# A change to a kernel

A Trainium2 kernel in raw Bass. Each change is traced through the code before it is run; then its result is given, and at the end why.

## The inputs

From the reference program:

~~~python
D_MODEL = 1024
BATCH = 1
SEQ = 512
DEPTH = 2
CHUNK = 64
N_META = 16
EPS = 1e-6
NEG = -1e30
D_FF = 2816
MIX_A = D_MODEL // 2
CONV_W = 3
B_HEADS = 8
B_KV_HEADS = 2
B_GROUP = B_HEADS // B_KV_HEADS
B_HEAD_DIM = 64
WINDOW = 128
WINDOW_CHUNKS = WINDOW // CHUNK
N_BUCKETS = 32
MAX_DIST = 128
POOL_WIDTH = D_MODEL // 2
POOL_GROUPS = 4
POOL_GROUP_DIM = POOL_WIDTH // POOL_GROUPS
POOL_WINDOWS = (2, 4, 8, 16)
M_HEADS = 4
M_HEAD_DIM = 128
M_WIDTH = M_HEADS * M_HEAD_DIM
N_EVEN = (DEPTH + 1) // 2
N_ODD = DEPTH // 2
EV_IN = 3 * MIX_A + B_HEADS * B_HEAD_DIM + 2 * B_KV_HEADS * B_HEAD_DIM
EV_CAT = MIX_A + B_HEADS * B_HEAD_DIM
OD_IN = POOL_WIDTH + 4 * M_WIDTH + 2 * M_HEADS
OD_CAT = POOL_WIDTH + M_WIDTH
kernel_name = 'hybrid_conv_swa_pool_mlstm_macaron'
_drawn_inputs = setup_inputs
def setup_inputs(seed: int = 0) -> dict:
    key = jax.random.key(seed)
    ks = jax.random.split(key, 17)
    f32 = jnp.float32
    def nrm(k, shape, s):
        return jax.random.normal(k, shape, f32) * s
    x = nrm(ks[0], (BATCH, SEQ, D_MODEL), 1.0)
    meta_tokens = nrm(ks[1], (N_META, D_MODEL), 1.0)
    rel_bias = nrm(ks[2], (N_BUCKETS, B_HEADS), 0.3)
    norm_gains = 1.0 + nrm(ks[3], (DEPTH, 3, D_MODEL), 0.02)
    final_norm = 1.0 + nrm(ks[4], (D_MODEL,), 0.02)
    ffn_w_gate = nrm(ks[5], (DEPTH, 2, D_MODEL, D_FF), D_MODEL ** -0.5)
    ffn_w_up = nrm(ks[6], (DEPTH, 2, D_MODEL, D_FF), D_MODEL ** -0.5)
    ffn_w_down = nrm(ks[7], (DEPTH, 2, D_FF, D_MODEL), D_FF ** -0.5)
    ev_w_in = nrm(ks[8], (N_EVEN, D_MODEL, EV_IN), D_MODEL ** -0.5)
    ev_conv_w = nrm(ks[9], (N_EVEN, CONV_W, MIX_A), CONV_W ** -0.5)
    ev_sinks = nrm(ks[10], (N_EVEN, B_HEADS), 0.5)
    ev_w_out = nrm(ks[11], (N_EVEN, EV_CAT, D_MODEL), EV_CAT ** -0.5)
    od_w_in = nrm(ks[12], (N_ODD, D_MODEL, OD_IN), D_MODEL ** -0.5)
    f_bias = jnp.broadcast_to(jnp.linspace(3.0, 6.0, M_HEADS, dtype=f32), (N_ODD, M_HEADS))
    od_b_gates = jnp.concatenate([jnp.zeros((N_ODD, M_HEADS), f32), f_bias], axis=-1) \
        + nrm(ks[13], (N_ODD, 2 * M_HEADS), 0.1)
    od_pool_w = nrm(ks[14], (N_ODD, POOL_GROUPS, POOL_GROUP_DIM, POOL_GROUP_DIM), POOL_GROUP_DIM ** -0.5)
    od_pool_scale = 0.5 + nrm(ks[15], (N_ODD, POOL_WIDTH), 0.05)
    od_w_out = nrm(ks[16], (N_ODD, OD_CAT, D_MODEL), OD_CAT ** -0.5)
    return {'x': x, 'meta_tokens': meta_tokens, 'rel_bias': rel_bias, 'norm_gains': norm_gains,
            'final_norm': final_norm, 'ffn_w_gate': ffn_w_gate, 'ffn_w_up': ffn_w_up, 'ffn_w_down': ffn_w_down,
            'ev_w_in': ev_w_in, 'ev_conv_w': ev_conv_w, 'ev_sinks': ev_sinks, 'ev_w_out': ev_w_out,
            'od_w_in': od_w_in, 'od_b_gates': od_b_gates, 'od_pool_w': od_pool_w,
            'od_pool_scale': od_pool_scale, 'od_w_out': od_w_out}
def setup_inputs(seed=0):
    import zlib
    import numpy as np
    out = dict(_drawn_inputs(seed))
    spreads = {}
    factors = {'final_norm': 2.871, 'ev_sinks': 8.0, 'od_pool_scale': 3.196}
    for name, (base, spread) in spreads.items():
        noise = np.random.default_rng([zlib.crc32(name.encode()), seed]).standard_normal(out[name].shape)
        drawn = base * np.exp(spread * noise) if base else spread * noise
        out[name] = __import__('jax').numpy.asarray(drawn.astype(out[name].dtype))
    for name, factor in factors.items():
        out[name] = (out[name] * factor).astype(out[name].dtype)
    return out
~~~

## The kernel

This version passes the check below. Parts that the changes do not touch are left out, as marked.

~~~python
import concourse.bass as bass
from concourse import mybir
from contextlib import ExitStack
F32 = mybir.dt.float32
F32R = mybir.dt.float32r
ALU = mybir.AluOpType
ACT = mybir.ActivationFunctionType
AX = mybir.AxisListType
P = 128
D_MODEL = 1024
D_FF = 2816
N_META = 16
# ... lines 13 to 16 left out
KT = D_MODEL // P
FT = D_FF // P
HALF = L // 2
BACK = 256
FRONT = L - BACK
RING = 4
CW = 8 * P
CHUNKS_UP = 2 * FT
# ... lines 25 to 54 left out
for _q in range(4):
    for _p in range(3):
        _first = len(JOBS)
        if (_q, _p) != (0, 0):
            JOBS += [(_q, _p, "up", _j) for _j in range(PASS_F[_p] // 2)]
# ... lines 60 to 159 left out
def tiles_before(tile, slot=None):
    slot = acc_slot(tile) if slot is None else slot
    return max([u + 1 for u in range(tile) if acc_slot(u) == slot], default=0)
HD = 64
TABLE = 320
REL0 = 191
KEYS = 208
GROUPS = [(None, 0)] + [(b, hh) for b in range(4) for hh in range(2)]
MH = 4
MC = 4
M_SCALE = float(P) ** -0.5
POOL_WINDOWS = (2, 4, 8, 16)
OD_ORDER = [("gates", 0), ("q", 0), ("q", 1), ("k", 0), ("v", 0), ("k", 1), ("v", 1), ("p", 0), ("p", 1),
            ("k", 2), ("v", 2), ("q", 2), ("k", 3), ("v", 3), ("q", 3), ("p", 2), ("p", 3),
            ("o", 0), ("o", 1), ("o", 2), ("o", 3)]
# ... lines 175 to 180 stand in the diff
def head_slot_keys(b):
    if b is None:
        return N_META, 0, 0
    if b == 0:
        return N_META, P, N_META
    return N_META, 3 * HD, N_META + HD * (2 * b - 1)
def trunk(nc, x_dram, gains, w_gu, w_dn, ev_in, ev_out, od_in, od_out, conv_w, sinks, rel_bias, gate_b, pool_w,
          pool_scale, ident_in, onehot_in, causal_in, sel_in, out):
    table_dram = nc.dram_tensor("bias_table", [P, 8, TABLE], F32, kind="Internal").ap()
    with ExitStack() as ctx:
        def sb(name, shape, dt=F32):
            return ctx.enter_context(nc.sbuf_tensor(name, shape, dt))
        def sem(name):
            return ctx.enter_context(nc.semaphore(name))
        x = sb("x", [P, KT, L])
# ... lines 196 to 203 left out
        rms = sb("rms", [P, L])
        gate = sb("gate", [P, L])
        ss = sb("ss", [P, L])
# ... lines 207 to 210 left out
        sq = sb("sq", [P, L])
        up = sb("up", [P, L])
# ... lines 213 to 217 left out
        ones = sb("ones", [P, P])
        ident = sb("ident", [P, P])
# ... lines 220 to 243 left out
        def arena(base, end):
            at = [base]
            def place(name, shape, dt=F32):
# ... lines 247 to 249 left out
                t = nc.alloc_sbuf_tensor_at(name, shape, dt, offset=at[0])
                at[0] += (size + 31) // 32 * 32
                assert at[0] <= end, name
# ... lines 253 to 304 left out
        cols = sb("cols", [P, 12, MH])
# ... lines 306 to 310 left out
        gates, f_abs, gates_low = sq, ss, up
        pool_u, pool_d = gate, (up[:, :], spare[:, 2, 0:L])
        o_sig, y_mem = ss, sq
        psum = ctx.enter_context(nc.psum_tensor("psum", [P, 8, 512], F32))
        x_in = [sem(f"x_in{j}") for j in range(KT)]
        gains_in, table_in, const_in = sem("gains_in"), sem("table_in"), sem("const_in")
        half_in, half_high, half_low = sem("half_in"), sem("half_high"), sem("half_low")
        raw_in = [sem(f"raw_in{j}") for j in range(RING + 1)]
        table_out, bias_in, odd_in, stored = sem("table_out"), sem("bias_in"), sem("odd_in"), sem("stored")
        ones_set = sem("ones_set")
        table_done, table_ready = sem("table_done"), sem("table_ready")
        wh_ready, wl_ready, chunk_done = sem("wh_ready"), sem("wl_ready"), sem("chunk_done")
        acc_free = sem("acc_free")
        xh_ready, xl_ready = sem("xh_ready"), sem("xl_ready")
        sq_ready, ss_ready, ss_zero, up_squares = sem("sq_ready"), sem("ss_ready"), sem("ss_zero"), sem("up_squares")
        ss_high, ss_low = sem("ss_high"), sem("ss_low")
        stat_done, root_ready, rms_ready = sem("stat_done"), sem("root_ready"), sem("rms_ready")
# ... lines 328 to 333 stand in the diff
        s_done, s_used, top_ready, exp_ready = sem("s_done"), sem("s_used"), sem("top_ready"), sem("exp_ready")
        probs_ready, pt_done, pt_ready = sem("probs_ready"), sem("pt_done"), sem("pt_ready")
        pv_done, at_h, at_l = sem("pv_done"), sem("at_h"), sem("at_l")
        z_ready, conv_ready, cv_h, cv_l = sem("z_ready"), sem("conv_ready"), sem("cv_h"), sem("cv_l")
        gates_ready, softplus_ready, rows_ready, rowexp_ready = sem("gates_ready"), sem("softplus_ready"), sem("rows_ready"), sem("rowexp_ready")
        cols_done, cols_ready = sem("cols_done"), sem("cols_ready")
        rows_zero, rows_high, rows_low, sel_ready = sem("rows_zero"), sem("rows_high"), sem("rows_low"), sem("sel_ready")
        tok_done, tok_ready, kw_ready = sem("tok_done"), sem("tok_ready"), sem("kw_ready")
        spread_done, darg_ready, decay_ready, qw_ready = sem("spread_done"), sem("darg_ready"), sem("decay_ready"), sem("qw_ready")
        h_turned, v_ones, vmeta_ready, kv_done = sem("h_turned"), sem("v_ones"), sem("vmeta_ready"), sem("kv_done")
        sd_ready, state_ready, num_done, outcome, h_ready = sem("sd_ready"), sem("state_ready"), sem("num_done"), sem("outcome"), sem("h_ready")
        pool_ready, pool_done, po_h, po_l = sem("pool_ready"), sem("pool_done"), sem("po_h"), sem("po_l")
        sig_ready, yd_ready, yd_h, yd_l = sem("sig_ready"), sem("yd_ready"), sem("yd_h"), sem("yd_l")
        a11_high, s3_high, s2_high = sem("a11_high"), sem("s3_high"), sem("s2_high")
        s1_high, s4_high, a22_high = sem("s1_high"), sem("s4_high"), sem("a22_high")
        s3_added, s1_added, s2_sum, s4_sum = sem("s3_added"), sem("s1_added"), sem("s2_sum"), sem("s4_sum")
# ... lines 350 to 371 left out
        def width(real):
            return BACK if real else HALF
        def std_product(f):
            return up2 if f == STD_F - 1 else up[:, :]
# ... lines 376 to 383 left out
        def back(slot, part):
            return psum[:, 2 * slot + 1, BACK * part:BACK * (part + 1)]
# ... lines 386 to 388 left out
            return ss_parts[:, part, :]
        def gain(v, m):
            return g_sb[:, bass.ds(KT * v + m, 1)]
        def quarter(t, slot, g):
            if is_down(g):
                return t[:, slot, :].rearrange("p (s c) -> p s c", s=2)[:, :, 0:reach(g) * P]
            return t[:, slot, :]
        def raw_quarter(kind, g):
            return quarter(raw, raw_slot(kind, g), g)
        def weights_of(q, g, i, k):
            _, p, _, d = JOBS[g]
            if is_down(g):
                c0 = (PASS_F0[p] + reach(g) * k) * P
                return w_dn[q * KT + 2 * d + 4 * i:q * KT + 2 * d + 4 * i + 2, :, c0:c0 + reach(g) * P].rearrange("s p c -> p s c")
            at = q * CHUNKS_UP + 2 * group_f(g)[i]
# ... lines 404 to 409 stand in the diff
            return xs, m
        def folded(f, j, part, real):
            return hf[:, j, HIDDEN_AT[f], part, 0:width(real)]
        def unfolded(f, j, real):
            return hw[:, j, HIDDEN_AT[f], 1, 0:width(real)]
        def real_from(name):
            return name == "od_out" or name[:4] == "ffn3"
        def store(queue, first, count, a, b):
            dst = out[first:first + count, :, a - N_META:b - N_META].rearrange("m p t -> p m t")
            queue.dma_start(dst, x[:, first:first + count, a:b]).then_inc(stored, 16)
        @block.sync
        def _(sp):
            def freed(key):
                before = RAW_BEFORE[key]
                if before is None:
# ... lines 425 to 441 left out
            def load(n, src, cols=CW):
                slot = n % RING
                freed(n)
                sp.dma_start(raw[:, slot, 0:cols], src).then_inc(raw_in[slot], 16)
# ... lines 446 to 508 left out
            for dst, src in ((ident[:, :], ident_in), (sink_sb[:, :], sinks), (conv_sb[:, :], conv_w),
# ... lines 510 to 546 left out
            a, b = ENDS[0]
            sp.wait_ge(out_ready, 4)
# ... lines 549 to 551 left out
            sp.wait_ge(out_ready, 6)
            store(sp, 6, 2, a, b)
            a, b = ENDS[1]
            for first, count, ready in ((0, 2, 2), (2, 2, 4), (6, 2, 6)):
                sp.wait_ge(out_ready, 6 + ready)
# ... lines 557 to 559 left out
        def _(act):
# ... lines 561 to 575 left out
            def warm(function):
                at = warmed[0]
                warmed[0] += 1
                act.wait_ge(ones_set, 1)
                act.activation(root_warm[:, at:at + 1], ones[:, 0:1], function)
# ... lines 581 to 635 left out
            def split_x(v, m, to):
                parts_of, at = to(m)
                act.activation(parts_of[:, at, 0, :], x[:, m, :], ACT.Copy, scale=gain(v, m)).then_inc(xh_ready, 1)
            def gained(v, m, real):
                at = B11 if m < 4 else B21
                act.activation(ff[:, at:at + 2, m % 4, 0:width(real)], halves(x[:, m, :], real), ACT.Copy,
                               scale=gain(v, m)).then_inc(xg_ready, 1)
            def first_forms(q, j, real):
# ... lines 644 to 646 left out
                act.activation(ff[:, T2, j, 0:w], ff[:, T1, j, 0:w], ACT.Copy, scale=-1.0).then_inc(t1_negative, 1)
# ... lines 648 to 651 left out
            def square(v, i, m, real=False):
# ... lines 653 to 655 left out
                act.activation(sq[:, lo:L], x[:, m, lo:L], ACT.Square).then_inc(sq_ready, 1)
            def high_sum(v):
                act.wait_ge(ss_ready, KT * (v + 1))
                act.activation(ss_part(0), ss[:, :], ACT.Copy).then_inc(ss_high, 1)
            def root(v, real=False):
                act.wait_ge(stat_done, v + 1)
                act.activation(two(rms[:, :], real), acc(3, real), ACT.Sqrt, scale=1.0 / D_MODEL,
                               bias=eps_sb[:, 0:1]).then_inc(root_ready, 1)
            def pair_root(v, real):
                act.wait_ge(stat_done, v + 1)
                for h in range(2):
                    last = act.activation(halves(rms, real)[:, h, :], psum[:, 4 * h + 3, 0:width(real)], ACT.Sqrt,
                                          scale=1.0 / D_MODEL, bias=eps_sb[:, 0:1])
                last.then_inc(root_ready, 1)
# ... lines 670 to 691 left out
            def p7_copy(n, real):
                to = halves((up2 if n % 2 else gate2), real)[:, 1, :]
                act.wait_ge(p7_done, n + 1)
                act.activation(to, psum[:, 4 * (n % 2) + 3, 0:width(real)], ACT.Copy, scale=-1.0).then_inc(p7_out, 1)
            def u_negative(n, real):
                to = halves((up2 if n % 2 else gate2), real)[:, 0, :]
                act.wait_ge(p6_done, n + 1)
                act.activation(to, psum[:, 4 * (n % 2) + 2, 0:width(real)], ACT.Copy, scale=-1.0).then_inc(u_out, 1)
            def hidden_high(g, real, b):
# ... lines 701 to 705 left out
                else:
                    act.wait_ge(a_out, 2 * g + 2)
                    act.activation(hs[:, k, 0, lo:L], up[:, lo:L], ACT.Copy).then_inc(hidden_highs, 1)
            def fold_a_highs(g, real):
                j = JOBS[g][3]
                act.wait_ge(a_out, 2 * g + 2)
                act.activation(folded(B11, j, 0, real), halves(up, real)[:, 0, :], ACT.Copy)
# ... lines 713 to 991 left out
            def down(q, p):
# ... lines 993 to 998 left out
                if last:
                    warm(ACT.Sqrt)
                for i in range(KT):
# ... lines 1002 to 1005 left out
                    if x_next and i == 7:
                        warm(ACT.Sqrt)
                    if not real:
                        act.wait_ge(chunk_done, n + 2 * i + 2)
                        act.wait_ge(acc_free, t + i)
                        act.activation(spare[:, 2, 0:BACK], back(i % 4, 1), ACT.Copy).then_inc(down_back, 1)
# ... lines 1012 to 1019 left out
                    elif last and i < KT - 1:
# ... lines 1021 to 1023 left out
                        act.activation(xm, xm, ACT.Copy, scale=gain(6, i)).then_inc(x_gained, 1)
# ... lines 1025 to 1048 left out
            def out_tiles(name, q):
                n, t, g, real = CHUNK[name], TILE[name], ENTERED[q], real_from(name)
                for i in range(KT):
                    if i == 7:
                        warm(ACT.Sqrt)
# ... lines 1054 to 1086 left out
            warm(ACT.Sqrt)
            act.wait_ge(ss_zero, 1)
            for m in range(KT):
                if m >= 2:
                    act.wait_ge(ss_ready, m - 1)
                act.activation((sq, up)[m % 2][:, :], x[:, m, :], ACT.Square).then_inc(sq_ready, 1)
# ... lines 1093 to 1198 left out
            for s in range(OD_TILES):
                next_high(CHUNK["od_in"] + s)
                if s == 1:
# ... lines 1202 to 1206 left out
                    act.activation(f, f, ACT.Exp, scale=-1.0).then_inc(act_step, 1)
                    act.wait_ge(act_step, 2)
                    act.activation(f, f, ACT.Ln, bias=1.0).then_inc(softplus_ready, 1)
                if s == 5:
                    act.wait_ge(rows_ready, 1)
                    for c in range(MC):
                        t0 = N_META + P * c
                        last = act.activation(r_w[:, t0:t0 + P], r_m[:, t0:t0 + P], ACT.Exp, scale=-1.0,
# ... lines 1215 to 1219 left out
                    act.activation(r_b[:, N_META:L], r_b[:, N_META:L], ACT.Exp, scale=-1.0).then_inc(rowexp_ready, 1)
                    act.wait_ge(rows_zero, 1)
                    act.activation(row_parts[0:MH, 0, :], r_m[:, N_META:L], ACT.Copy, scale=-1.0)
# ... lines 1223 to 1244 left out
                if s in POOL_SLOT:
                    g = POOL_SLOT.index(s)
                    act.wait_ge(pool_done, g + 1)
                    act.activation(hs[:, g, 0, N_META:L], psum[:, POOL_BANK[g], :], ACT.Copy,
                                   scale=pools_sb[:, g:g + 1]).then_inc(po_h, 1)
                if s >= 17:
                    h = s - 17
                    act.wait_ge(acc_free, TILE["od_in"] + s + 1)
                    act.activation(o_sig[:, N_META:L], o_sig[:, N_META:L], ACT.Sigmoid).then_inc(sig_ready, 1)
                    act.wait_ge(yd_ready, h + 1)
                    act.activation(hs[:, 4 + h, 0, N_META:L], y_mem[:, N_META:L], ACT.Copy).then_inc(yd_h, 1)
            out_tiles("od_out", 3)
            groups(3)
            down(3, 2)
            for h, (a, b) in enumerate(ENDS):
# ... lines 1260 to 1269 stand in the diff
        def _(pool):
            steps = [0]
            def link(ins):
                steps[0] += 1
                ins.then_inc(pool_step, 1)
                pool.wait_ge(pool_step, steps[0])
            def clear_ss(v):
                if v:
                    pool.wait_ge(stat_done, v)
                pool.memset(ss[:, :], 0.0).then_inc(ss_zero, 1)
                pool.wait_ge(ss_zero, v + 1)
            def accumulate_s3(g):
                slot = raw_slot("s3", g)
                pool.wait_ge(raw_in[slot], RAW_COUNT["s3", g])
                pool.dma_start(landing("s3", g), weights_of(JOBS[g][0], g, 1, 0), accum_op=ALU.add).then_inc(s3_added, 16)
# ... lines 1285 to 1322 left out
            for s in range(OD_TILES):
# ... lines 1324 to 1327 left out
                if s in A2_SLOT:
# ... lines 1329 to 1331 left out
                    for c in range(3):
                        pool.tensor_scalar(k_w[:, c, :], k_tok[:, c, :], cols[:, 4 + c, h:h + 1], None, ALU.mult)
                    pool.tensor_scalar(k_w[0:N_META, 3, :], k_tok[0:N_META, 3, :], cols[0:N_META, 7, h:h + 1],
                                       None, ALU.mult).then_inc(kw_ready, 1)
                if OD_ORDER[s][0] == "p":
                    g = OD_ORDER[s][1]
                    w = POOL_WINDOWS[g]
                    pool.wait_ge(acc_free, TILE["od_in"] + s + 1)
                    src, lo = pool_u[:, :], 1
                    for r in range(g + 1):
                        dst = spare[:, r % 2, 0:L]
                        link(pool.tensor_tensor(dst[:, lo:L], src[:, lo:L], src[:, lo - (1 << r):L - (1 << r)], ALU.add))
                        src, lo = dst, lo + (2 << r)
                    if g >= 2:
                        pool.wait_ge(pool_done, g - 1)
                    d = pool_d[g % 2]
                    link(pool.tensor_scalar(d[:, N_META:L], src[:, N_META:L], 1.0 / w, None, ALU.mult))
                    pool.tensor_tensor(d[:, N_META:L], d[:, N_META:L], pool_u[:, N_META:L],
                                       ALU.subtract).then_inc(pool_ready, 1)
            pool.wait_ge(yd_l, 4)
            clear_ss(5)
# ... lines 1353 to 1359 stand in the diff
        def _(dve):
            steps = [0]
            def link(ins):
                steps[0] += 1
                ins.then_inc(dve_step, 1)
                dve.wait_ge(dve_step, steps[0])
            def low(n):
                slot = n % RING
                dve.wait_ge(wh_ready, n + 1)
                for name in ENTRY.values():
                    if n == CHUNK[name] + 2:
                        dve.wait_ge(p5_done, 2 * groups_before_chunk(n))
                w = chunk_cols(n)
                dve.tensor_tensor(wl[:, slot, 0:w], raw[:, slot, 0:w], f32(wh[:, ring_high(n), 0:w]), ALU.subtract).then_inc(wl_ready, 1)
            def low_gates(n):
# ... lines 1375 to 1429 left out
            def add_square(v, i, real=False):
                lo = N_META if real else 0
                dve.wait_ge(sq_ready, i + (KT * v + 1))
                dve.tensor_tensor(ss[:, lo:L], ss[:, lo:L], sq[:, lo:L], ALU.add).then_inc(ss_ready, 1)
                dve.wait_ge(ss_ready, i + (KT * v + 1))
            def low_sum(v):
                dve.wait_ge(ss_high, SPLIT[v] + 1)
                dve.tensor_tensor(ss_part(1), ss[:, :], f32(ss_part(0)), ALU.subtract).then_inc(ss_low, 1)
            def low_x(v, m, to):
                dve.wait_ge(xh_ready, m + (KT * SPLIT[v] + 1))
                parts_of, at = to(m)
                dve.scalar_tensor_tensor(out=parts_of[:, at, 1, :], in0=x[:, m, :], scalar=gain(v, m),
                                         in1=f32(parts_of[:, at, 0, :]), op0=ALU.mult, op1=ALU.subtract).then_inc(xl_ready, 1)
# ... lines 1443 to 1478 left out
            def norm(v, real=False):
                dve.wait_ge(root_ready, v + 1)
                lo = N_META if real else 0
                dve.reciprocal(rms[:, lo:L], rms[:, lo:L]).then_inc(rms_ready, 1)
                dve.wait_ge(rms_ready, v + 1)
            def scaled(dst, slot, real=False):
                return dve.tensor_tensor(dst, acc(slot, real), two(rms[:, :], real), ALU.mult)
# ... lines 1486 to 1490 left out
            def down_residual(m, slot):
                downs[0] += 1
                dve.scalar_tensor_tensor(out=gate[:, 0:FRONT], in0=front(slot), scalar=0.5, in1=rms[:, 0:FRONT],
                                         op0=ALU.mult, op1=ALU.mult)
                dve.wait_ge(down_back, downs[0])
                link(dve.tensor_tensor(gate[:, FRONT:L], back(slot, 0), spare[:, 2, 0:BACK], ALU.add))
                link(dve.scalar_tensor_tensor(out=gate[:, FRONT:L], in0=gate[:, FRONT:L], scalar=0.5, in1=rms[:, FRONT:L],
                                              op0=ALU.mult, op1=ALU.mult))
                return dve.tensor_tensor(x[:, m, :], x[:, m, :], gate[:, :], ALU.add)
            def real_residual(m, slot):
                link(dve.scalar_tensor_tensor(out=gate[:, N_META:L], in0=acc(slot, True), scalar=0.5, in1=rms[:, N_META:L],
# ... lines 1502 to 1505 left out
            def c22(n, real):
# ... lines 1507 to 1509 left out
                if leads(g):
                    u = halves((up2 if n % 2 else gate2), real)[:, 0, :]
                    bank = psum[:, 4 * (n % 2) + 1, 0:width(real)]
                    dve.wait_ge(u_out, n + 1)
                    dve.wait_ge(p5_done, n + 1)
                    link(dve.tensor_tensor(bank, bank, u, ALU.subtract))
# ... lines 1516 to 1523 left out
            def gate_a_out(g, real):
                dve.wait_ge(p3_done, 2 * g + 1)
                dve.tensor_tensor(halves(gate, real), rows_a(0, real), halves(rms, real), ALU.mult).then_inc(a_out, 1)
            rooted = {}
            def gate_a_root(g, real):
                lo = N_META if real else 0
                dve.wait_ge(silu_done, 2 * ups_before(g) + 1)
                dve.tensor_tensor(gate[:, lo:L], gate[:, lo:L], rms[:, lo:L], ALU.mult).then_inc(dve_step, 1)
                steps[0] += 1
                rooted["a", g] = steps[0]
            def up_a_out(g, real):
                dve.wait_ge(p3_done, 2 * g + 2)
                if folds(g):
                    dve.wait_ge(dve_step, rooted["a", g])
                    dve.scalar_tensor_tensor(out=halves(up, real), in0=rows_a(4, real), scalar=0.5, in1=halves(gate, real),
                                             op0=ALU.mult, op1=ALU.mult).then_inc(a_out, 1)
                else:
                    dve.wait_ge(silu_done, 2 * ups_before(g) + 1)
                    dve.tensor_tensor(halves(up, real), rows_a(4, real), halves(gate, real), ALU.mult).then_inc(a_out, 1)
            def gate_b_scale(g, real):
                lo = N_META if real else 0
                dve.wait_ge(c21_out, 2 * g + 1)
                dve.tensor_tensor(gate2[:, lo:L], gate2[:, lo:L], rms[:, lo:L], ALU.mult).then_inc(b_scaled, 1)
            def gate_b_root(g, real):
                lo = N_META if real else 0
                dve.wait_ge(silu_done, 2 * ups_before(g) + 2)
                dve.tensor_tensor(gate2[:, lo:L], gate2[:, lo:L], rms[:, lo:L], ALU.mult).then_inc(dve_step, 1)
# ... lines 1551 to 1570 left out
            def hidden_low(g, real, b):
# ... lines 1572 to 1577 left out
                else:
                    dve.wait_ge(hidden_highs, count + 1)
                    source = up
                dve.tensor_tensor(hs[:, k, 1, lo:L], source[:, lo:L], f32(hs[:, k, 0, lo:L]), ALU.subtract).then_inc(hl_ready, 1)
            def fold_first(g, real):
                j = JOBS[g][3]
                dve.wait_ge(a_out, 2 * g + 2)
                dve.tensor_tensor(unfolded(T1, j, real), halves(up, real)[:, 0, :], halves(up, real)[:, 1, :],
                                  ALU.subtract).then_inc(fold_summed, 1)
            def fold_a_lows(g, real):
                j = JOBS[g][3]
                dve.wait_ge(fold_high, 2 * turned_before(g) + 1)
                dve.tensor_tensor(folded(B11, j, 1, real), halves(up, real)[:, 0, :], f32(folded(B11, j, 0, real)), ALU.subtract)
                dve.tensor_tensor(folded(T1, j, 1, real), unfolded(T1, j, real), f32(folded(T1, j, 0, real)),
                                  ALU.subtract).then_inc(fold_low, 1)
            def fold_others(g, real):
                j, count = JOBS[g][3], 4 * turned_before(g)
                dve.wait_ge(b_up, ups_before(g) + 1)
                dve.tensor_tensor(unfolded(T3, j, real), halves(up2, real)[:, 1, :], halves(up, real)[:, 1, :],
                                  ALU.subtract).then_inc(fold_summed, 1)
                dve.wait_ge(fold_summed, count + 2)
                dve.scalar_tensor_tensor(out=unfolded(T2, j, real), in0=unfolded(T3, j, real), scalar=-1.0,
                                         in1=halves(up, real)[:, 0, :], op0=ALU.mult, op1=ALU.subtract).then_inc(fold_summed, 1)
# ... lines 1601 to 1952 left out
            dve.memset(ones[:, :], 1.0).then_inc(ones_set, 1)
            dve.wait_ge(ones_set, 1)
            dve.tensor_copy(ones_r[:, :], ones[:, :]).then_inc(ones_set, 1)
# ... lines 1956 to 1967 left out
            for m in range(KT):
                dve.wait_ge(sq_ready, m + 1)
                dve.tensor_tensor(ss[:, :], ss[:, :], (sq, up)[m % 2][:, :], ALU.add).then_inc(ss_ready, 1)
# ... lines 1971 to 2022 left out
            def softmax_scores(i):
# ... lines 2024 to 2046 left out
                link(dve.tensor_reduce(tp, pr, AX.X, ALU.max))
                link(dve.tensor_tensor(tp, tp, sk, ALU.max))
                link(dve.tensor_scalar(tp, tp, -1.0, None, ALU.mult))
                dve.tensor_tensor(sink_e[0:nq, i % 3, 0:nh], sk, tp, ALU.add).then_inc(top_ready, 1)
            def softmax_probs(i):
# ... lines 2052 to 2056 left out
                link(dve.tensor_tensor(tt, tt, sink_e[0:nq, i % 3, 0:nh], ALU.add))
                link(dve.reciprocal(tt, tt))
# ... lines 2059 to 2072 left out
            def conv_taps(j):
                dve.wait_ge(z_ready, j + 1)
                y = conv_x[:, :]
                link(dve.tensor_scalar(y, zbuf[:, 0:L], conv_sb[:, 3 * j:3 * j + 1], None, ALU.mult))
                for tap in (1, 2):
                    link(dve.scalar_tensor_tensor(out=y, in0=zbuf[:, tap:tap + L], scalar=conv_sb[:, 3 * j + tap:3 * j + tap + 1],
# ... lines 2079 to 2088 left out
            for s in range(EV_TILES):
# ... lines 2090 to 2104 left out
                if s == 4:
                    dve.wait_ge(bias_in, 48)
                    for e in range(8):
                        dve.tensor_scalar(bias_n[:, e, 0:N_META], ones[:, 0:N_META], rb_far[:, e:e + 1], None, ALU.mult)
                    dve.memset(bias_n[0:HD, :, KEYS - HD:KEYS], NEG)
                    dve.memset(bias_n[HD:P, :, N_META:N_META + HD], NEG)
                    link(dve.memset(bias_0[0:HD, :, N_META + HD:N_META + P], NEG))
# ... lines 2112 to 2119 left out
            def gate_biases():
                link(dve.scalar_tensor_tensor(out=gates[0:36, :], in0=gates[0:36, :], scalar=gateb_sb[0:36, 0:1],
                                              in1=gates_low[0:36, :], op0=ALU.add, op1=ALU.add))
                dve.tensor_scalar(m_prev[:, 0:1], ones[0:MH, 0:1], 0.0, None, ALU.mult).then_inc(gates_ready, 1)
            gate_spans = [(0, N_META)] + [(N_META + P * c, P) for c in range(MC)]
            def forget_sums():
                dve.wait_ge(softplus_ready, 1)
                link(dve.scalar_tensor_tensor(out=r_m[:, :], in0=gates[32:36, :], scalar=0.0, in1=f_abs[32:36, :],
                                              op0=ALU.min, op1=ALU.subtract))
                for t0, w in gate_spans:
                    last = dve.tensor_tensor_scan(r_b[:, t0:t0 + w], ones[0:MH, 0:w], r_m[:, t0:t0 + w], 0.0, ALU.mult, ALU.add)
                link(last)
                link(dve.tensor_tensor(r_a, gates[0:MH, :], r_b[:, :], ALU.subtract))
            def running_max(first, end_span):
                for c in range(first, end_span):
                    t0, w = gate_spans[c]
                    link(dve.tensor_tensor_scan(r_m[:, t0:t0 + w], r_a[:, t0:t0 + w], r_a[:, t0:t0 + w],
# ... lines 2137 to 2139 left out
                    link(dve.tensor_tensor(m_prev[:, c + 1:c + 2], r_b[:, end:end + 1], r_m[:, end:end + 1], ALU.add))
                if end_span == len(gate_spans):
                    dve.tensor_tensor(r_b[:, :], r_b[:, :], r_m[:, :], ALU.add).then_inc(rows_ready, 1)
            def decay_args(h):
                dve.wait_ge(spread_done, h + 1)
                dve.wait_ge(cols_ready, 3)
                for c in range(MC):
                    last = dve.scalar_tensor_tensor(out=decay[:, c, :], in0=psum[:, 5, P * c:P * (c + 1)],
                                                    scalar=cols[:, c, h:h + 1], in1=causal[:, :], op0=ALU.add, op1=ALU.add)
# ... lines 2149 to 2153 left out
            def scores_and_states(h):
# ... lines 2155 to 2160 left out
                kv = [psum[:, bank, at:at + P + 1] for bank in (6, 7) for at in (0, 256)]
                link(dve.tensor_copy(state[:, 0, :], kv[0]))
                for c in range(1, MC):
                    ins = dve.scalar_tensor_tensor(out=state[:, c, :], in0=state[:, c - 1, :], scalar=dec[:, c - 1:c],
                                                   in1=kv[c], op0=ALU.mult, op1=ALU.add)
                    if c < MC - 1:
                        link(ins)
                ins.then_inc(state_ready, 1)
            def memory_out(h):
                dve.wait_ge(outcome, 2 * h + 1)
                link(dve.tensor_tensor(den[:, :], den[:, :], cols[:, 8:8 + MC, h], ALU.max))
                link(dve.reciprocal(den[:, :], den[:, :]))
# ... lines 2173 to 2178 left out
            for s in range(OD_TILES):
# ... lines 2180 to 2183 left out
                if s == 0:
                    dve.tensor_tensor(two(gates_low[0:36, :]), psum[64:100, 2 * slot:2 * slot + 2, 0:HALF],
                                      two(rms[64:100, :]), ALU.mult)
                    dve.tensor_tensor(two(gates[0:36, :]), psum[0:36, 2 * slot:2 * slot + 2, 0:HALF], two(rms[0:36, :]),
                                      ALU.mult).then_inc(acc_free, 1)
                    dve.wait_ge(acc_free, t + 1)
                elif kind in "kvq":
                    if g >= 2:
                        dve.wait_ge(kv_done, g - 1)
                    if kind == "q":
                        dve.tensor_tensor(mqT[:, g % 2, :], acc(slot, True), rms[:, N_META:L], ALU.mult).then_inc(acc_free, 1)
# ... lines 2195 to 2220 left out
                if s == COLS_SLOT:
                    dve.wait_ge(odd_in, 48)
                    dve.wait_ge(cols_done, 1)
                    flat = cols[:, :, :].rearrange("p c h -> p (c h)")
# ... lines 2225 to 2237 left out
                                             in1=f32(hs[:, g, 0, N_META:L]), op0=ALU.mult, op1=ALU.subtract).then_inc(po_l, 1)
                if s >= 17:
                    h = s - 17
                    dve.wait_ge(sig_ready, h + 1)
                    dve.wait_ge(outcome, 2 * h + 2)
                    dve.tensor_tensor(y_mem[:, N_META:L], o_sig[:, N_META:L], h_mem[:, h, :], ALU.mult).then_inc(yd_ready, 1)
                    dve.wait_ge(yd_h, h + 1)
                    dve.tensor_tensor(hs[:, 4 + h, 1, N_META:L], y_mem[:, N_META:L], f32(hs[:, 4 + h, 0, N_META:L]),
                                      ALU.subtract).then_inc(yd_l, 1)
            out_tiles("od_out", 3)
            groups(3)
            down(3, 2)
            def last_residual(h):
                a, b = ENDS[h]
                dve.wait_ge(end_done, h + 1)
# ... lines 2253 to 2281 stand in the diff
        @block.tensor
        def _(pe):
            def passes(outs, slot, col, both, k, start, stop, beside=False, at=None):
                w = slice(col * P, (col + 1) * P)
                at = k if at is None else at
                high, low = wh[:, 3 + slot, w], wl[:, slot, w]
                steps = ((high, 0), (high, 1)) if beside else ((high, 0), (high, 1), (low, 0))
                for p, (weights, part) in enumerate(steps):
                    for dst, tok in outs:
                        last = pe.matmul(dst, weights, both[:, at, part, tok],
                                         start=start and p == 0, stop=stop and p == len(steps) - 1)
                return last
            def ffn_passes(acc_at, slot, col, both, k, start, stop):
                w = slice(col * P, (col + 1) * P)
                a, b = front(acc_at), slice(FRONT, L)
# ... lines 2297 to 2302 left out
            def from_x(n, tile, v=None, real=False, first=False, between=None, wide=False, beside=False, both=late):
# ... lines 2304 to 2309 left out
                for k in range(KT):
# ... lines 2311 to 2316 left out
                    parts_of, at = both(k)
                    last = passes(outs, n % RING, k, parts_of, k, k == 0, k == KT - 1, beside, at)
                last.then_inc(chunk_done, 1)
            def sums(v, slot, real=False):
# ... lines 2321 to 2325 left out
                last.then_inc(stat_done, 1)
# ... lines 2327 to 2329 left out
            def pair_sums(v, real):
# ... lines 2331 to 2334 left out
                lo, w = (N_META, BACK) if real else (0, HALF)
                for h in range(2):
                    last = pe.matmul(psum[:, 4 * h + 3, 0:w], ones[:, :], ss[:, lo + w * h:lo + w * (h + 1)], start=True, stop=True)
                last.then_inc(stat_done, 1)
            def product(g, kind, s, x_form, bank, start, real, q=None, js=None):
# ... lines 2340 to 2342 left out
                for j in range(count) if js is None else js:
# ... lines 2344 to 2352 left out
                    cols = slice(512 * s + P * j, 512 * s + P * (j + 1))
                    pe.matmul(psum[:, bank, 0:w], wh[:, slot, cols], high_x, start=start and j == 0, stop=False,
                              skip_group_check=True)
                    pe.matmul(psum[:, bank, 0:w], wh[:, slot, cols], low_x, start=False, stop=False, skip_group_check=True)
                    last = pe.matmul(psum[:, bank, 0:w], left[:, left_slot, cols], high_x, start=False, stop=j == count - 1,
# ... lines 2358 to 2376 left out
            def p7(n, real, q=None, js=None):
# ... lines 2378 to 2380 left out
                if enters(g) and JOBS[g][0]:
                    pe.wait_ge(root_ready, V_FFN[JOBS[g][0]] + 1)
# ... lines 2383 to 2695 left out
            for _ in range(10):
                pe.matmul(psum[:, 7, 0:P], ones[:, :], ones[:, :], start=True, stop=True)
            for c in range(2 * STD_F):
                free(c)
                if c == 3:
                    pe.wait_ge(root_ready, 1)
# ... lines 2702 to 2708 left out
            def v_transposes():
                pe.wait_ge(acc_free, TILE["ev_in"] + 6)
                pe.wait_ge(far_ready, 1)
                for b in range(4):
                    t0 = N_META + P * b
                    pe.transpose(psum[:, 6, P * b:P * (b + 1)], vT[:, t0:t0 + P], ident[:, :])
                for b in range(3):
                    pe.transpose(psum[0:80, 7, P * b:P * (b + 1)], far_src[:, b, :], ident[:, :])
                pe.transpose(psum[0:N_META, 7, 3 * P:4 * P], vT[:, 0:N_META], ident[:, :]).then_inc(vt_done, 1)
            def scores(i):
# ... lines 2719 to 2732 left out
                for e in (0, 2, 1, 3):
# ... lines 2734 to 2736 left out
                    at = 256 * (e % 2)
                    last = pe.matmul(psum[:, 4 + half, at:at + (N_META + P if b == 0 else KEYS)],
                                     qT[rows, tile, N_META + P * b:N_META + P * (b + 1)], keys, start=True, stop=True)
                last.then_inc(s_done, 1)
            def transpose_probs(i):
# ... lines 2742 to 2747 left out
                if b is None:
                    for e in range(8):
                        last = pe.transpose(psum[0:N_META, 7, N_META * e:N_META * (e + 1)],
                                            probs[0:N_META, i % 3, N_META * e:N_META * (e + 1)], ident[0:N_META, 0:N_META])
# ... lines 2752 to 2755 left out
                for e in range(4):
                    pr = probs[:, i % 3, e * nk:(e + 1) * nk]
                    pe.transpose(psum[0:far, 7, P * e:P * (e + 1)], pr[:, 0:far], ident[:, :])
                    last = pe.transpose(psum[:, 6, P * e:P * (e + 1)], pr[:, far:nk], ident[:, :])
# ... lines 2760 to 2785 left out
            for s in range(EV_TILES):
                t = TILE["ev_in"] + s
                free(t)
                if s == 3:
                    pe.wait_ge(root_ready, 2)
# ... lines 2791 to 2811 left out
            def turn_columns():
                pe.wait_ge(rowexp_ready, 1)
                pe.wait_ge(acc_free, TILE["od_in"] + 4)
                for c in range(MC):
                    t0 = N_META + P * c
                    pe.transpose(psum[:, 5, MH * c:MH * (c + 1)], r_a[:, t0:t0 + P], ident[0:MH, 0:MH])
                    if c < 3:
                        pe.transpose(psum[:, 5, MH * (4 + c):MH * (5 + c)], r_ws[:, t0:t0 + P], ident[0:MH, 0:MH])
                    pe.transpose(psum[:, 5, MH * (8 + c):MH * (9 + c)], r_b[:, t0:t0 + P], ident[0:MH, 0:MH])
                pe.transpose(psum[0:N_META, 5, MH * 7:MH * 8], r_ws[:, 0:N_META], ident[0:MH, 0:MH]).then_inc(cols_done, 1)
            def token_major(h):
# ... lines 2823 to 2831 left out
                for c in range(3):
                    t0 = N_META + P * c
                    pe.transpose(psum[:, 4, P * c:P * (c + 1)], mkT[:, j, t0:t0 + P], ident[:, :])
                pe.transpose(psum[0:N_META, 4, 3 * P:4 * P], mkT[:, j, 0:N_META], ident[:, :])
                for c in range(4):
                    t0 = N_META + P * c
                    last = pe.transpose(psum[:, 7, P * c:P * (c + 1)], mvT[:, j, t0:t0 + P], ident[:, :])
                last.then_inc(tok_done, 1)
            def spread(h):
# ... lines 2841 to 2846 left out
                for j, bank in enumerate((5, 6)):
                    pe.matmul(psum[:, bank, :], sel[:, h, :], row_parts[:, j, :], start=True, stop=True)
                pe.transpose(psum[0:N_META, 7, 0:P], mvT[:, h % 2, 0:N_META], ident[:, :]).then_inc(spread_done, 1)
            def scores_and_updates(h):
# ... lines 2851 to 2860 left out
                for c, (kc, vc, rows) in enumerate(((3, 4, N_META), (0, 0, P), (1, 1, P), (2, 2, P))):
                    bank, at = 6 + c // 2, 256 * (c % 2)
                    last = pe.matmul(psum[:, bank, at:at + P + 1], k_w[0:rows, kc, :], v_tok[0:rows, vc, :],
# ... lines 2864 to 2872 left out
            def turn_back(h):
# ... lines 2874 to 2878 left out
                for c in range(MC):
                    last = pe.transpose(psum[:, 4, P * c:P * (c + 1)], h_tok[:, c, :], ident[:, :])
# ... lines 2881 to 2889 left out
            for s in range(OD_TILES):
                t = TILE["od_in"] + s
                free(t)
                if s == 3:
                    pe.wait_ge(root_ready, 5)
# ... lines 2895 to 2904 left out
                    token_major(A_SLOT.index(s))
                if s == COLS_SLOT:
                    turn_columns()
                if s in D_SLOT:
                    turn_back(D_SLOT.index(s))
                if s in A2_SLOT:
                    spread(A2_SLOT.index(s))
                if s in B_SLOT:
                    scores_and_updates(B_SLOT.index(s))
            def odd_ready(k):
                if k < 4:
                    pe.wait_ge(po_l, k + 1)
                else:
                    pe.wait_ge(yd_l, k - 3)
            for m in range(KT):
# ... lines 2920 to 2925 stand in the diff
                for part in range(2):
                    n = CHUNKS - 2 + part
                    pe.wait_ge(wl_ready, n + 1)
# ... lines 2929 to 2943 stand in the diff
    import numpy as np
    import concourse.bacc as bacc
    from concourse.bass_utils import run_bass_kernel_spmd
    f = np.float32
    def tiles(w):
        k, m = w.shape
        return np.ascontiguousarray(w.reshape(k // P, P, m // P, P).transpose(2, 1, 0, 3).reshape(m // P, P, k))
    def columns(v):
        return v.reshape(-1, P).T
    x_t = np.concatenate([np.asarray(meta_tokens), np.asarray(x)[0]], axis=0).T.reshape(KT, P, L).transpose(1, 0, 2)
    gains = np.concatenate([columns(np.asarray(norm_gains).reshape(-1)), columns(np.asarray(final_norm))], axis=1)
    gate_up = np.stack([np.asarray(ffn_w_gate), np.asarray(ffn_w_up)], axis=2)
    gate_up = gate_up.reshape(4, 2, KT, P, FT, P).transpose(0, 4, 1, 3, 2, 5).reshape(4 * CHUNKS_UP, P, CW)
    down = np.asarray(ffn_w_down).reshape(4, FT, P, KT, P).transpose(0, 3, 2, 1, 4).reshape(4 * KT, P, D_FF)
    pair = [h for t in range(4) for h in (t, t + 4)]
# ... lines 2959 to 2967 left out
    gate_w = np.zeros((D_MODEL, P), f)
    gate_w[:, 0:MH], gate_w[:, 32:32 + MH] = w[:, 2560:2564], w[:, 2564:2568]
    at = {"p": 0, "q": 512, "k": 1024, "v": 1536, "o": 2048}
    od_cols = [at[kind] + P * j + tile_cols for kind, j in OD_ORDER[1:]]
# ... lines 2972 to 2984 left out
    data = {
# ... lines 2986 to 2991 left out
        "ident": np.eye(P, dtype=f), "onehot": onehot, "causal": causal, "sel": sel,
# ... lines 2993 to 3003 left out
    return np.ascontiguousarray(y.reshape(D_MODEL, SEQ).T)[None]
~~~

## The check

Each version is built for the chip and then run in the instruction-level simulator with its race detector on. The run must end, and the outputs must be finite and agree with the reference within bounds. A version can fail by a data race, a semaphore race, a deadlock, NaN or inf, wrong values, a read of memory that it has not written, or a refusal by the build. The simulator fills memory that was never written with NaN and refuses most reads of bytes that still belong to an earlier tile.

## Change 1, to the kernel above

~~~diff
--- before.py
+++ after.py
@@ -175,6 +175,7 @@
 A_SLOT, A2_SLOT, B_SLOT, C_SLOT, D_SLOT = (6, 9, 12, 15), (7, 10, 13, 16), (8, 11, 14, 17), (9, 12, 15, 18), (10, 13, 16, 19)
 COLS_SLOT = 6
 ENDS = ((N_META, N_META + BACK), (N_META + BACK, L))
+SUM_BANK, SPREAD_BANK = (0, 4), (2, 0)
 POOL_SLOT, POOL_BANK = (11, 14, 17, 19), (4, 4, 4, 7)
 def head_place(hh_i, e):
     return 2 * (hh_i + e // 4) + e % 2, e // 2 % 2
@@ -328,6 +329,7 @@
         silu_ready, hh_ready, hl_ready = sem("silu_ready"), sem("hh_ready"), sem("hl_ready")
         end_done, end_x, x_gained = sem("end_done"), sem("end_x"), sem("x_gained")
         out_ready, final_pool, rms_copied = sem("out_ready"), sem("final_pool"), sem("rms_copied")
+        root_spread = sem("root_spread")
         act_step, dve_step, pool_step = sem("act_step"), sem("dve_step"), sem("pool_step")
         far_ready, vt_done, vt_ready = sem("far_ready"), sem("vt_done"), sem("vt_ready")
         band_ready = sem("band_ready")
@@ -404,6 +406,8 @@
             return w_gu[at:at + 2, :, 512 * k:512 * k + 512].rearrange("s p c -> p s c")
         def landing(kind, g):
             return raw[:, raw_slot(kind, g), :].rearrange("p (s c) -> p s c", s=2)[:, :, 0:reach(g) * P]
+        def token_roots(h):
+            return cols[:, h, 0:2]
         def early(m):
             return (xs0_first, m) if m < X0_FIRST else (xs0, m - X0_FIRST)
         def late(m):
@@ -1260,10 +1264,10 @@
                 act.wait_ge(end_x, h + 1)
                 act.activation(up[:, a:b], x[:, KT - 1, a:b], ACT.Square).then_inc(up_squares, 1)
                 act.wait_ge(stat_done, 7 + h)
-                act.activation(rms[:, a:b], psum[:, h, 0:BACK], ACT.Sqrt, scale=1.0 / D_MODEL,
+                act.activation(token_roots(h), psum[:, SUM_BANK[h]:SUM_BANK[h] + 2, 0], ACT.Sqrt, scale=1.0 / D_MODEL,
                                bias=eps_sb[:, 0:1]).then_inc(root_ready, 1)
-                act.wait_ge(rms_ready, 7 + h)
-                act.activation(psum[:, 2 + h, 0:BACK], rms[:, a:b], ACT.Copy).then_inc(rms_copied, 1)
+                act.wait_ge(root_spread, 2 * h + 2)
+                act.activation(rms[:, a:b], psum[:, SPREAD_BANK[h] + 1, 0:BACK], ACT.Copy).then_inc(rms_copied, 1)
             act.wait_ge(final_pool, 4)
             store(act, 4, 2, a, b)
         @block.gpsimd
@@ -1353,7 +1357,7 @@
             groups(3)
             pool.wait_ge(x_gained, KT - 1)
             for h, (a, b) in enumerate(ENDS):
-                pool.wait_ge(rms_ready, 7 + h)
+                pool.wait_ge(rms_copied, h + 1)
                 for m in (4, 5):
                     pool.tensor_tensor(x[:, m, a:b], x[:, m, a:b], rms[:, a:b], ALU.mult).then_inc(final_pool, 1)
         @block.vector
@@ -2253,29 +2257,35 @@
                 link(dve.scalar_tensor_tensor(out=gate[:, a:b], in0=psum[:, 6 + h, 0:BACK], scalar=0.5, in1=rms[:, a:b],
                                               op0=ALU.mult, op1=ALU.mult))
                 dve.tensor_tensor(x[:, KT - 1, a:b], x[:, KT - 1, a:b], gate[:, a:b], ALU.add).then_inc(end_x, 1)
+            def root_columns(h):
+                a, b = ENDS[h]
+                dve.wait_ge(root_ready, 7 + h)
+                link(dve.reciprocal(token_roots(h), token_roots(h)))
+                for c in range(2):
+                    last = dve.tensor_scalar(sq[:, a + P * c:a + P * (c + 1)], ident[:, :], token_roots(h)[:, c:c + 1],
+                                             None, ALU.mult)
+                last.then_inc(rms_ready, 1)
             def last_norm(h):
                 a, b = ENDS[h]
-                dve.wait_ge(root_ready, 7 + h)
-                dve.reciprocal(rms[:, a:b], rms[:, a:b]).then_inc(rms_ready, 1)
-                dve.wait_ge(rms_ready, 7 + h)
+                dve.wait_ge(root_spread, 2 * h + 1)
                 dve.wait_ge(x_gained, KT - 1)
-                dve.tensor_tensor(x[:, 0, a:b], x[:, 0, a:b], rms[:, a:b], ALU.mult).then_inc(out_ready, 1)
-                dve.wait_ge(rms_copied, h + 1)
-                for m in (1, 2, 3):
-                    dve.tensor_tensor(x[:, m, a:b], x[:, m, a:b], psum[:, 2 + h, 0:BACK], ALU.mult).then_inc(out_ready, 1)
+                for m in (0, 1, 2, 3):
+                    dve.tensor_tensor(x[:, m, a:b], x[:, m, a:b], psum[:, SPREAD_BANK[h], 0:BACK], ALU.mult).then_inc(out_ready, 1)
             def last_tiles(h):
                 a, b = ENDS[h]
-                dve.wait_ge(rms_copied, h + 1)
+                dve.wait_ge(root_spread, 2 * h + 1)
                 dve.wait_ge(end_x, h + 1)
-                dve.tensor_tensor(x[:, 6, a:b], x[:, 6, a:b], psum[:, 2 + h, 0:BACK], ALU.mult).then_inc(out_ready, 1)
-                dve.scalar_tensor_tensor(out=x[:, 7, a:b], in0=x[:, 7, a:b], scalar=gain(6, 7), in1=psum[:, 2 + h, 0:BACK],
+                dve.tensor_tensor(x[:, 6, a:b], x[:, 6, a:b], psum[:, SPREAD_BANK[h], 0:BACK], ALU.mult).then_inc(out_ready, 1)
+                dve.scalar_tensor_tensor(out=x[:, 7, a:b], in0=x[:, 7, a:b], scalar=gain(6, 7), in1=psum[:, SPREAD_BANK[h], 0:BACK],
                                          op0=ALU.mult, op1=ALU.mult).then_inc(out_ready, 1)
             last_residual(0)
             dve.wait_ge(up_squares, 1)
             dve.tensor_tensor(ss[:, ENDS[0][0]:ENDS[0][1]], ss[:, ENDS[0][0]:ENDS[0][1]], up[:, ENDS[0][0]:ENDS[0][1]],
                               ALU.add).then_inc(ss_ready, 1)
+            root_columns(0)
+            last_residual(1)
             last_norm(0)
-            last_residual(1)
+            root_columns(1)
             last_tiles(0)
             last_norm(1)
             last_tiles(1)
@@ -2920,6 +2930,19 @@
                 mixed("od_out", m, odd_ready, real=True)
             groups(3)
             down(3, 2)
+            def token_sums(h, squares, start, stop):
+                for c in range(2):
+                    at = ENDS[h][0] + P * c
+                    last = pe.matmul(psum[:, SUM_BANK[h] + c, 0:1], squares[:, at:at + P], ones[:, 0:1],
+                                     start=start, stop=stop)
+                return last
+            def spread_root(h):
+                pe.wait_ge(rms_ready, 7 + h)
+                for bank in (SPREAD_BANK[h], SPREAD_BANK[h] + 1):
+                    for c in range(2):
+                        at = ENDS[h][0] + P * c
+                        last = pe.matmul(psum[:, bank, P * c:P * (c + 1)], ones[:, :], sq[:, at:at + P], start=True, stop=True)
+                    last.then_inc(root_spread, 1)
             free(TILES - 1)
             wide = PASS_F[2] // 2
             for h, (a, b) in enumerate(ENDS):
@@ -2929,15 +2952,16 @@
                     for k in range(wide * part, wide * (part + 1)):
                         if h == 1 and k == 5:
                             pe.wait_ge(ss_ready, KT * 7)
-                            pe.matmul(psum[:, 0, 0:BACK], ones[:, :], ss[:, ENDS[0][0]:ENDS[0][1]],
-                                      start=True, stop=True).then_inc(stat_done, 1)
-                            pe.matmul(psum[:, 1, 0:BACK], ones[:, :], ss[:, a:b], start=True, stop=False)
+                            token_sums(0, ss, True, True).then_inc(stat_done, 1)
+                            token_sums(1, ss, True, False)
+                        if h == 1 and k == 9:
+                            spread_root(0)
                         last = passes([(psum[:, 6 + h, 0:BACK], slice(a, b))], n % RING, k - wide * part, hs, k,
                                       k == 0, k == 2 * wide - 1)
                 last.then_inc(end_done, 1)
             pe.wait_ge(up_squares, 2)
-            pe.matmul(psum[:, 1, 0:BACK], ones[:, :], up[:, ENDS[1][0]:ENDS[1][1]],
-                      start=False, stop=True).then_inc(stat_done, 1)
+            token_sums(1, up, False, True).then_inc(stat_done, 1)
+            spread_root(1)
 def kernel(x, meta_tokens, rel_bias, norm_gains, final_norm, ffn_w_gate, ffn_w_up, ffn_w_down, ev_w_in, ev_conv_w,
            ev_sinks, ev_w_out, od_w_in, od_b_gates, od_pool_w, od_pool_scale, od_w_out):
     import math
~~~

### Trace

1. Hunks in order.
   - The constants add `SUM_BANK = (0, 4)` and `SPREAD_BANK = (2, 0)`.
   - A semaphore `root_spread` is added.
   - `token_roots(h)` is `cols[:, h, 0:2]`, two fp32 per partition.
   - ACT now takes the square root of column 0 of two banks into `cols`, then copies bank `SPREAD_BANK[h] + 1` into `rms[:, a:b]`.
   - Pool waits on `rms_copied` instead of `rms_ready`.
   - DVE gains `root_columns`, which writes `sq`. `last_norm` and `last_tiles` read bank `SPREAD_BANK[h]`, and the DVE call order changes.
   - PE gains `token_sums` and `spread_root`, placed at `k == 5`, `k == 9` and after the loop.

2. Arithmetic of `token_sums`. The stationary operand is `squares[:, at:at + P]`, [128,128]; the moving operand is `ones[:, 0:1]`. Since a matmul gives `lhsT.T @ rhs`, partition m of the output holds the sum over channels of token at+m. For h=0, tokens 16..143 go to bank 0 and 144..271 to bank 1. For h=1, tokens 272..399 go to bank 4 and 400..527 to bank 5. `psum[:, 0:2, 0]` is [128,2] with step 512, matching `cols[:, h, 0:2]`. Scale 1/1024 and eps are as before.

3. Arithmetic of the spread. `sq[:, a + P*c : ...]` is `ident` times the per-partition root: a diagonal whose column n holds token n's reciprocal root. `ones` transposed times it puts that value on all 128 partitions. Off-diagonals are 0 times a finite number. Two chunks fill 256 columns, exactly `BACK`. The result is what `rms[:, a:b]` held before.

4. Accumulation bits. Do two `start=True` writes in one bank spoil each other in `spread_root`? Per the Trainium skill's page on PSUM, a first matmul clears bits of the bank and not data, and neither chunk accumulates, so chunk 0 stays. For h=1, `token_sums(1, ss, True, False)` opens banks 4 and 5, one group in each. Until `token_sums(1, up, False, True)`, PE writes only bank 7 (`6 + h`) and banks 2, 3. No start falls in 4 or 5, so `up` is added.

5. Are banks 4 and 5 free at k=5? Slot s is banks 2s and 2s+1. Tiles 0..6 of the last down use slots 0,1,2,3,0,1,2, so slot 2 is read latest, by the residual of tile 6. PE waits `ss_ready, KT * 7` = 56. The 56th increment is the DVE add after `last_residual(0)`, behind the sum of tile 6's square, whose input that residual made. `real_residual` links its accumulator read, so DVE itself has waited for it. Banks 2, 3 (tile 5) and 0, 1 (tile 4) were emptied earlier.

6. Does k=9 exist? `PASS_F` is left out. The loop covers `2 * wide` steps in two chunks. The passes sum to 22; the folded passes place `reach(g) * P` columns in half a 1024-column slot, so they hold at most 8 each. That leaves at least 6 for the last pass; 10 (6, 6, 10) is likely, with k=5 opening part 1 and k=9 as its last step. This is inferred, not printed: a last pass of 8 or less would leave `spread_root(0)` uncalled.

7. Deadlock trace with wide=5. PE finishes h=0, `end_done`=1. DVE runs `last_residual(0)`, `end_x`=1; ACT squares, `up_squares`=1; DVE adds, `ss_ready`=56, and then waits `root_ready` 7. PE at k=5 passes and raises `stat_done` to 7; ACT raises `root_ready` to 7. DVE writes the diagonals, `rms_ready`=7. PE at k=9 passes, `root_spread` 1 then 2. Nothing in this chain needs `end_done` 2, since `root_columns(0)` stands before `last_residual(1)`. ACT copies to `rms`, `rms_copied`=1. PE ends, `end_done`=2.

8. Second half. DVE `last_residual(1)` gives `end_x`=2. ACT has finished its first copy and squares, `up_squares`=2. PE sums, `stat_done`=8; ACT `root_ready`=8. DVE runs `last_norm(0)`, then `root_columns(1)`, `rms_ready`=8, before `last_tiles(0)`. PE gives `root_spread` 3 and 4. DVE `last_norm(1)` waits 3 and ACT waits 4. The chain closes.

9. The increments in `spread_root` sit inside the bank loop: count 1 means bank 2 is complete, 2 bank 3, 3 bank 0, 4 bank 1. DVE waits `2h + 1`, ACT `2h + 2`, each for the bank it reads.

10. Bank conflicts. DVE reads bank 2 while PE writes or ACT reads bank 3: distinct. PE writes 7 while DVE reads 6 in `last_residual(0)`. ACT reads 0, 1 after `stat_done` 7 while PE writes 4, 5, 7. `spread_root(1)` rewrites 0, 1 only after `rms_ready` 8, which needs `root_ready` 8, later than ACT's h=0 root. DVE reads 0 while ACT reads 1. All are disjoint or ordered.

11. Is `rms` overwritten while still needed? `last_residual(1)` reads `rms[:, 272:528]`; ACT's h=0 copy touches 16..271. ACT's h=1 copy follows its own `end_x, 2` wait, so that read is done. `last_residual(0)` is complete before `end_x` 1. Pool reads h's columns after `rms_copied, h + 1`, attached to the copy.

12. `sq` and `cols`. The last squares in `sq` are consumed by DVE adds behind `sq_ready`; tile 7 uses `up`. PE reads `sq` columns 16..271 while `root_columns(1)` writes 272..527. `cols` is an `sb` tensor; its printed readers are in the odd mixer, a phase whose outputs feed everything here. The in-place reciprocal is linked before `tensor_scalar` reads its scalar, closing the same-engine hazard. The increment on the second `tensor_scalar` also covers the first, the Vector queue being strict FIFO.

13. Output counts. `last_norm(0)` gives 4, `last_tiles(0)` 6, `last_norm(1)` 10, `last_tiles(1)` 12. SP's waits 4, 6, 8, 10, 12 match tiles 0..3 and 6, 7. Tile 6's gain is covered by `x_gained, KT - 1` waited in `last_norm(0)`. `final_pool` still reaches 4.

14. Operands. The DVE multiplies have one PSUM input; Pool touches only SBUF; matmul operands are fp32 SBUF, outputs within a bank. A one-column fp32 moving operand breaks no stated limit. One more semaphore is small growth, though the total cannot be formed.

15. Weighing. No fault found. The riskiest new access is PE's write of banks 4 and 5 at k=5, closed by `pe.wait_ge(ss_ready, KT * 7)` behind the linked residual. The remaining doubt is the unseen `PASS_F[2]` and builder treatment of a one-column matmul. The forecast is a pass.

Verdict before the run: it passes the check (chance of passing: 85 in 100).

### Result

The version passed the check.

## Why change 1 passed

A near version failed with a data race:

~~~text
PsumBankConflict: PSUM bank conflict (core 0): DVE READ(psum) and the earlier Activation READ(psum) both use PSUM bank 2, partitions 0-31, and nothing orders them: the earlier instruction is Activation instruction #1528 and engine DVE is only synchronized with Activation instructions through #1527.
Prior Instruction I-4869 : ACT Activation wait:S[root_spread]>=1 out=[dt.float32@rms_set+16:[[528, 128], [1, 256]]] in=[dt.float32@psum_set+1024:[[4096, 128], [1, 256]], 0, 1, 0] func=ActivationFunctionType.Copy  update:S[rms_copied]++1
[cut]
~~~

From that version to this one:

~~~diff
--- before.py
+++ after.py
@@ -176,5 +176,5 @@
 COLS_SLOT = 6
 ENDS = ((N_META, N_META + BACK), (N_META + BACK, L))
-SUM_BANK = (0, 4)
+SUM_BANK, SPREAD_BANK = (0, 4), (2, 0)
 POOL_SLOT, POOL_BANK = (11, 14, 17, 19), (4, 4, 4, 7)
 def head_place(hh_i, e):
@@ -1267,6 +1267,6 @@
                 act.activation(token_roots(h), psum[:, SUM_BANK[h]:SUM_BANK[h] + 2, 0], ACT.Sqrt, scale=1.0 / D_MODEL,
                                bias=eps_sb[:, 0:1]).then_inc(root_ready, 1)
-                act.wait_ge(root_spread, h + 1)
-                act.activation(rms[:, a:b], psum[:, 2 + h, 0:BACK], ACT.Copy).then_inc(rms_copied, 1)
+                act.wait_ge(root_spread, 2 * h + 2)
+                act.activation(rms[:, a:b], psum[:, SPREAD_BANK[h] + 1, 0:BACK], ACT.Copy).then_inc(rms_copied, 1)
             act.wait_ge(final_pool, 4)
             store(act, 4, 2, a, b)
@@ -2268,14 +2268,14 @@
             def last_norm(h):
                 a, b = ENDS[h]
-                dve.wait_ge(root_spread, h + 1)
+                dve.wait_ge(root_spread, 2 * h + 1)
                 dve.wait_ge(x_gained, KT - 1)
                 for m in (0, 1, 2, 3):
-                    dve.tensor_tensor(x[:, m, a:b], x[:, m, a:b], psum[:, 2 + h, 0:BACK], ALU.mult).then_inc(out_ready, 1)
+                    dve.tensor_tensor(x[:, m, a:b], x[:, m, a:b], psum[:, SPREAD_BANK[h], 0:BACK], ALU.mult).then_inc(out_ready, 1)
             def last_tiles(h):
                 a, b = ENDS[h]
-                dve.wait_ge(root_spread, h + 1)
+                dve.wait_ge(root_spread, 2 * h + 1)
                 dve.wait_ge(end_x, h + 1)
-                dve.tensor_tensor(x[:, 6, a:b], x[:, 6, a:b], psum[:, 2 + h, 0:BACK], ALU.mult).then_inc(out_ready, 1)
-                dve.scalar_tensor_tensor(out=x[:, 7, a:b], in0=x[:, 7, a:b], scalar=gain(6, 7), in1=psum[:, 2 + h, 0:BACK],
+                dve.tensor_tensor(x[:, 6, a:b], x[:, 6, a:b], psum[:, SPREAD_BANK[h], 0:BACK], ALU.mult).then_inc(out_ready, 1)
+                dve.scalar_tensor_tensor(out=x[:, 7, a:b], in0=x[:, 7, a:b], scalar=gain(6, 7), in1=psum[:, SPREAD_BANK[h], 0:BACK],
                                          op0=ALU.mult, op1=ALU.mult).then_inc(out_ready, 1)
             last_residual(0)
@@ -2939,8 +2939,9 @@
             def spread_root(h):
                 pe.wait_ge(rms_ready, 7 + h)
-                for c in range(2):
-                    at = ENDS[h][0] + P * c
-                    last = pe.matmul(psum[:, 2 + h, P * c:P * (c + 1)], ones[:, :], sq[:, at:at + P], start=True, stop=True)
-                last.then_inc(root_spread, 1)
+                for bank in (SPREAD_BANK[h], SPREAD_BANK[h] + 1):
+                    for c in range(2):
+                        at = ENDS[h][0] + P * c
+                        last = pe.matmul(psum[:, bank, P * c:P * (c + 1)], ones[:, :], sq[:, at:at + P], start=True, stop=True)
+                    last.then_inc(root_spread, 1)
             free(TILES - 1)
             wide = PASS_F[2] // 2
~~~

The place most likely to break is the spread of the reciprocal roots, which DVE and ACT both read as soon as PE has written it. The near version wrote one bank, `psum[:, 2 + h, ...]`. There ACT's copy into `rms` and DVE's multiplies in `last_norm` both waited for `root_spread` at `h + 1`, and the other wait there (`x_gained`) does not follow that copy, so nothing ordered these reads.

The message shows this for h = 0. The ACT Copy waits `root_spread` >= 1 and reads `psum_set+1024`, and 1024 / 512 is bank 2. The DVE instruction is cut off; it is likely the first multiply of `last_norm(0)`. The rule comes from the message and from the Trainium skill's PSUM page: two engines in one bank and quadrant need an order, reads against reads included.

In this version `for bank in (SPREAD_BANK[h], SPREAD_BANK[h] + 1)` makes two copies. DVE reads bank 2 and then bank 0, after counts 1 and 3. ACT reads bank 3 and then bank 1, after counts 2 and 4. `SPREAD_BANK[1] = 0` also keeps the second half off bank 3. Banks 0 and 1 are rewritten only after `rms_ready` 8, which follows ACT's root of the first half.

The kernel before the change was protected by `dve.wait_ge(rms_copied, h + 1)`, and took tile 0 from `rms` in SBUF.

On a chip. No chip run of this version is shown, and a pass in the simulator leaves that open.

The trace in hindsight. The forecast was right. Steps 9 and 10 decided it: the counts 1 to 4 name banks 2, 3, 0 and 1, and in reading the spread DVE and ACT never share a bank. Step 6 rested on the left-out `PASS_F` and inferred wide = 5. The pass settles that `k == 9` is reached, because otherwise `root_spread` would stay at 0 and DVE would wait for ever. Step 5 took the slots of the last tiles from the usual order of four, since `acc_slot` is not printed. The run's clean race check shows that PE's writes to banks 4 and 5 are ordered, but does not by itself show the slots. The pass also settles the doubt in step 15 about how the builder treats a one-column matmul.

To carry over. When a change removes a wait that ordered two engines' reads of one PSUM bank, check that each engine now reads its own bank, or that another wait orders the reads. A shared wait on the producer orders neither reader against the other.
